# A change to a kernel

A Trainium2 kernel in Tile for eight cores. Each change is traced through the code before it is run; then its result is given, and at the end why.

## The inputs

From the reference program:

~~~python
D_MODEL = 2048
BATCH = 1
SEQ = 512
DEPTH = 1
N_META = 16
D_MIX = D_MODEL
ATTN_WIDTH = D_MIX // 2
MLSTM_WIDTH = D_MIX - ATTN_WIDTH
ATTN_HEAD_DIM = 64
ATTN_HEADS = ATTN_WIDTH // (2 * ATTN_HEAD_DIM)
ATTN_V_DIM = 2 * ATTN_HEAD_DIM
ROPE_THETA = 10000.0
Q_BLOCK = 128
PAD_LEN = Q_BLOCK - N_META
MLSTM_HEADS = 4
MLSTM_V_DIM = MLSTM_WIDTH // MLSTM_HEADS
MLSTM_QK_DIM = MLSTM_V_DIM // 2
MLSTM_CHUNK = 64
CONV_WIDTH = 4
FORGET_BIAS_INIT = 3.0
PEER_HEADS = 8
PEER_N_KEYS = 128
PEER_N_EXPERTS = PEER_N_KEYS * PEER_N_KEYS
PEER_SUB_DIM = 128
PEER_KEY_DIM = 2 * PEER_SUB_DIM
PEER_TOPK = 16
PEER_TOK_BLOCK = 128
EPS = 1e-6
NEG = -1e30
IN_SIZES = (
    ATTN_HEADS * 2 * ATTN_HEAD_DIM,
    ATTN_HEADS * 2 * ATTN_HEAD_DIM,
    ATTN_HEADS * ATTN_V_DIM,
    MLSTM_HEADS * MLSTM_QK_DIM,
    MLSTM_HEADS * MLSTM_QK_DIM,
    MLSTM_HEADS * MLSTM_V_DIM,
    MLSTM_HEADS * MLSTM_V_DIM,
    MLSTM_HEADS,
    MLSTM_HEADS,
)
IN_COLS = sum(IN_SIZES)
def setup_float32(seed: int = 0) -> dict:
    key = jax.random.key(0)
    ks = jax.random.split(key, 18)
    f32 = jnp.float32
    nrm = lambda k, shape, scale: scale * jax.random.normal(k, shape, f32)
    return {
        'x': nrm(ks[0], (BATCH, SEQ, D_MODEL), 1.0),
        'meta_tokens': nrm(ks[1], (N_META, D_MODEL), 1.0),
        'norm_mix_w': 1.0 + nrm(ks[2], (DEPTH, D_MODEL), 0.02),
        'w_in': nrm(ks[3], (DEPTH, D_MODEL, IN_COLS), D_MODEL ** -0.5),
        'attn_lambda_qk': nrm(ks[4], (DEPTH, 4, ATTN_HEAD_DIM), 0.1),
        'attn_subln_w': 1.0 + nrm(ks[5], (DEPTH, ATTN_V_DIM), 0.02),
        'mlstm_conv_w': nrm(ks[6], (DEPTH, CONV_WIDTH, 2 * MLSTM_HEADS * MLSTM_QK_DIM), CONV_WIDTH ** -0.5),
        'mlstm_conv_b': nrm(ks[7], (DEPTH, 2 * MLSTM_HEADS * MLSTM_QK_DIM), 0.02),
        'mlstm_i_b': nrm(ks[8], (DEPTH, MLSTM_HEADS), 0.1),
        'mlstm_f_b': FORGET_BIAS_INIT + nrm(ks[9], (DEPTH, MLSTM_HEADS), 0.5),
        'mlstm_norm_w': 1.0 + nrm(ks[10], (DEPTH, MLSTM_WIDTH), 0.02),
        'w_out': nrm(ks[11], (DEPTH, D_MIX, D_MODEL), D_MIX ** -0.5),
        'norm_ffn_w': 1.0 + nrm(ks[12], (DEPTH, D_MODEL), 0.02),
        'peer_w_q': nrm(ks[13], (DEPTH, D_MODEL, PEER_HEADS * PEER_KEY_DIM), D_MODEL ** -0.5),
        'peer_sub_keys': nrm(ks[14], (DEPTH, PEER_HEADS, 2, PEER_N_KEYS, PEER_SUB_DIM), PEER_SUB_DIM ** -0.5),
        'peer_u': nrm(ks[15], (DEPTH, PEER_N_EXPERTS, D_MODEL), D_MODEL ** -0.5),
        'peer_v': nrm(ks[16], (DEPTH, PEER_N_EXPERTS, D_MODEL), D_MODEL ** -0.5),
        'norm_final_w': 1.0 + nrm(ks[17], (D_MODEL,), 0.02),
    }
def setup_float32(seed=0):
    import zlib
    import numpy as np
    out = dict(_drawn_inputs(seed))
    spreads = {}
    factors = {'norm_mix_w': 2.743,
     'attn_lambda_qk': 8.0,
     'attn_subln_w': 5.126,
     'mlstm_conv_b': 8.0,
     'mlstm_i_b': 64.0,
     'mlstm_norm_w': 8.0,
     'norm_ffn_w': 8.0,
     'peer_w_q': 6.42,
     'peer_sub_keys': 6.43,
     'peer_u': 7.066,
     'peer_v': 6.408,
     'norm_final_w': 8.004}
    for name, (base, spread) in spreads.items():
        noise = np.random.default_rng([zlib.crc32(name.encode()), seed]).standard_normal(out[name].shape)
        drawn = base * np.exp(spread * noise) if base else spread * noise
        out[name] = __import__('jax').numpy.asarray(drawn.astype(out[name].dtype))
    for name, factor in factors.items():
        out[name] = (out[name] * factor).astype(out[name].dtype)
    return out
def setup_inputs():
    return {k: jnp.asarray(v).astype(jnp.bfloat16) for k, v in setup_float32(0).items()}
~~~

## The kernel

This version passes the check below. Parts that the changes do not touch are left out, as marked.

~~~python
import math
import ml_dtypes
import numpy as np
import concourse.bass as bass
import concourse.tile as tile
from concourse import mybir
from concourse.kernels.custom_comms.mesh import (
    tile_mesh_allgather_device,
    tile_mesh_alltoall_device,
    tile_mesh_reducescatter_device,
)
F = mybir.dt.float32
B = mybir.dt.bfloat16
H = mybir.dt.float16
U32 = mybir.dt.uint32
AF = mybir.ActivationFunctionType
ALU = mybir.AluOpType
AX = mybir.AxisListType
RG = [list(range(8))]
EPS = 1e-6
ALL = ("core_a", "core_b", "hbm")
def input_shard_spec():
    return {
        "peer_w_q": (None, None, ALL),
        "peer_sub_keys": (None, ALL, None, None, None),
        "peer_u": (None, ALL, None),
        "peer_v": (None, ALL, None),
        "mlstm_norm_w": (None, ALL),
        "mlstm_i_b": (None, ("core_a", "core_b")),
        "mlstm_f_b": (None, ("core_a", "core_b")),
    }
def _tables():
# ... lines 33 to 36 left out
    rot = np.zeros((128, 128), np.float32)
# ... lines 38 to 46 left out
    lut = np.tile(np.arange(16, dtype=np.float32)[None, :], (16, 1)).reshape(1, 256).repeat(128, 0)
# ... lines 48 to 52 left out
def kernel(tc, ins, outs, dbg=None):
    nc = tc.nc
    te, ve, se, ge, sy = nc.tensor, nc.vector, nc.scalar, nc.gpsimd, nc.sync
    ftab, iot = _tables()
    d_f = nc.inline_tensor(ftab, name="c_ftab")
    d_iot = nc.inline_tensor(iot, name="c_iot")
    x1d = nc.dram_tensor("x1d", [64, 2048], H)
    pid = nc.partition_id()
    hd = pid // 2
    AO, BO, CO = 0, 65536, 131072
    NB = {"z": 3, "tp": 2, "at": 3}
    with (
        tc.tile_pool(name="big", bufs=1) as big,
        tc.tile_pool(name="ps", bufs=1, space=bass.MemoryType.PSUM) as psp,
    ):
        cnt = [0]
        def sb(name, shape, dt, off):
            cnt[0] += 1
            return big.tile(list(shape), dt, name=name, offset=off, tag=f"{name}_{cnt[0]}")
        def ps(kind, dt=F):
            n = 512 if dt == F else 1024
            cnt[0] += 1
            return psp.tile([128, n], dt, name=f"ps{cnt[0]}", tag=kind, bufs=NB[kind])
        alt = [0]
        def acc():
            alt[0] += 1
            return ps("z" if alt[0] % 2 else "at")
        cur = [0]
        def bump(name, shape, dt):
            n = int(np.prod(shape[1:])) * mybir.dt.size(dt)
            n = (n + 31) // 32 * 32
            t = sb(name, shape, dt, cur[0])
            cur[0] += n
            return t
        def rsqrt(dst, src, scale):
            se.activation(dst, src, AF.Sqrt, bias=epsT[0:dst.shape[0]], scale=scale)
            ve.reciprocal(dst, dst)
        C2 = CO + 12288
        TOP = 212800
        PERS = TOP - 4608
        cur[0] = PERS
        identF = bump("identF", [128, 128], F)
        identB = bump("identB", [128, 128], B)
        identH = bump("identH", [128, 128], H)
        blk = bump("blk", [128, 128], F)
        onesF = bump("onesF", [128, 128], F)
        onesB = bump("onesB", [128, 128], B)
        vT = bump("vT", [128, 48], F)
# ... lines 101 to 105 left out
        assert cur[0] <= TOP, cur[0] - TOP
        def tiny(name, n, dt=F):
            return bump(name, [128, n], dt)
        winQ = sb("winQ", [128, 16, 256], B, AO)
        xlo = sb("xlo", [128, 16, 528], H, AO + 8192)
        winM = sb("winM", [128, 16, 256], B, AO + 25088)
        winG = sb("winG", [128, 16, 2], B, AO + 33280)
        xhi = sb("xhi", [128, 16, 528], H, AO + 33344)
        winN = sb("winN", [128, 16, 384], B, AO + 50240)
        diag = [sb(f"dg{i}", [128, 4, 128], H, AO + 62528 + 1024 * i) for i in range(2)]
        lamt = sb("lamt", [128, 256], B, AO + 64576)
        xnp = [sb(f"xn{p}", [128, 4, 512], B, BO + 4096 * p) for p in range(4)]
        xm = sb("xm", [16, 2048], B, BO + 16384)
        vecA = sb("vecA", [16, 128], B, BO + 20480)
        vec = sb("vec", [48, 128], B, BO + 20736)
        ftmp = sb("ftmp", [128, 128], F, BO + 21248)
        xmt = sb("xmt", [128, 16, 16], F, BO + 21760)
        cur[0] = C2
        rsbc = bump("rsbc", [128, 528], F)
        rcos = bump("rcos", [128, 528], F)
        rsin = bump("rsin", [128, 528], F)
        rotm = bump("rotm", [128, 128], F)
        zr = [bump(f"zr{i}", [128, 528], F) for i in range(2)]
        ra = bump("ra", [128, 528], F)
        cmT = bump("cmT", [128, 128], F)
        mpre = [bump(f"mpre{i}", [128, 532], H) for i in range(2)]
        qr = bump("qr", [128, 528], F)
        kr = bump("kr", [128, 528], F)
        Z2 = bump("Z2", [2, 528], F)
        rcy0 = sb("rcy0", [128, 528], F, AO + 22592)
        rcy1 = ra
        rowS = bump("rowS", [1, 528], F)
        rowM = sb("rowM", [1, 528], F, C2 + 4224)
        rowI = sb("rowI", [1, 528], F, AO + 20480)
        rowC = sb("rowC", [1, 528], F, C2 + 2112)
        vmhi = bump("vmhi", [128, 5, 258], H)
        vmlo = bump("vmlo", [128, 5, 256], H)
        osig = bump("osig", [128, 4, 128], F)
        subw = bump("subw", [128, 128], F)
        subB = bump("subB", [128, 128], B)
        mnw = bump("mnw", [128, 128], B)
        m16 = [bump(f"m16{i}", [128, 528], H) for i in range(2)]
        Pt = [bump(f"P{i}", [128, 2, 528], H) for i in range(2)]
        At = [bump(f"A{i}", [128, 528], H) for i in range(4)]
        ATt = [bump(f"AT{i}", [128, 5, 128], H) for i in range(2)]
        Wt = [bump(f"W{i}", [128, 512], F) for i in range(2)]
        dgm = bump("dgm", [128, 4, 128], F)
        SW = bump("SW", [128, 5, 512], H)
        mix = bump("mix", [128, 4, 260], F)
        junk = bump("junk", [128, 512], B)
        gb = bump("gb", [1, 4], F)
        gbB = bump("gbB", [1, 4], B)
        ssqp = bump("ssqp", [128, 5, 4], F)
        rs5 = tiny("rs5", 8)
        nrs = tiny("nrs", 8)
        ccol = tiny("ccol", 8)
        emt = tiny("emt", 4)
        lam = tiny("lam", 4)
# ... lines 164 to 170 left out
        x3 = x2.rearrange("(t p) d -> p t d", p=128)
        w2 = ins["w_in"][0].rearrange("(k p) c -> p k c", p=128)
        cw = ins["mlstm_conv_w"][0]
        se.dma_start(identF[:], d_f[:, 1184:1312])
        se.dma_start(vecA[:], ins["norm_mix_w"][0].rearrange("(k p) -> k p", p=128))
        for p in range(4):
            sy.dma_start(xnp[p][:], x3[:, :, p * 512:(p + 1) * 512])
            kk = slice(p * 4, p * 4 + 4)
            sy.dma_start(winQ[:, kk, 0:128], w2[:, kk, bass.ds(pid * 128, 128)])
            sy.dma_start(winQ[:, kk, 128:256], w2[:, kk, bass.ds(1024 + pid * 128, 128)])
        sy.dma_start(xm[:], ins["meta_tokens"][:, :])
        sy.dma_start(winG[:, :, 0:1], w2[:, :, bass.ds(6144 + hd, 1)])
        sy.dma_start(winG[:, :, 1:2], w2[:, :, bass.ds(6148 + hd, 1)])
        sy.dma_start(rcos[:], d_f[:, 0:528])
        sy.dma_start(rsin[:], d_f[:, 528:1056])
        sy.dma_start(rotm[:], d_f[:, 1056:1184])
        sy.dma_start(gbB[:, 0:1], ins["mlstm_i_b"][:, :])
        sy.dma_start(gbB[:, 1:2], ins["mlstm_f_b"][:, :])
        sy.dma_start(vec[0:16], ins["norm_ffn_w"][0].rearrange("(k p) -> k p", p=128))
        sy.dma_start(vec[16:20], cw[:, bass.ds(hd * 128, 128)])
        sy.dma_start(vec[20:24], cw[:, bass.ds(512 + hd * 128, 128)])
        sy.dma_start(vec[24:25], ins["mlstm_conv_b"][:, bass.ds(hd * 128, 128)])
        sy.dma_start(vec[25:26], ins["mlstm_conv_b"][:, bass.ds(512 + hd * 128, 128)])
        sy.dma_start(ftmp[:], d_f[:, 1504:1632])
        for tile_, lst in ((winM, ((3072 + hd * 128, 0), (3584 + hd * 128, 128))),
                           (winN, ((2048 + pid * 128, 0), (4096 + pid * 128, 128), (5120 + pid * 128, 256)))):
            for src, dst in lst:
                for hf in range(2):
                    kk = slice(hf * 8, hf * 8 + 8)
                    sy.dma_start(tile_[:, kk, dst:dst + 128], w2[:, kk, bass.ds(src, 128)])
        sy.dma_start(cmT[:], d_f[:, 1888:2016])
        sy.dma_start(lamt[:], ins["attn_lambda_qk"][:, :, :].flatten().partition_broadcast(128))
        sy.dma_start(subB[:], ins["attn_subln_w"][0].partition_broadcast(128))
        sy.dma_start(mnw[:], ins["mlstm_norm_w"][0].partition_broadcast(128))
        sy.dma_start(blk[:], d_f[:, 1376:1504])
        sy.dma_start(lut[:], d_f[:, 1632:1888])
        ve.tensor_copy(identB[:], identF[:])
        pv = ps("tp", B)
        te.transpose(pv[:, 0:16], vecA[:], identB[0:16, 0:16])
        ve.tensor_copy(vT[:, 0:16], pv[:, 0:16])
        ve.tensor_copy(identH[:], identF[:])
        ve.memset(onesF[:], 1.0)
        ve.memset(onesB[:], 1.0)
        ve.memset(epsT[:], EPS)
        ve.memset(ssqp[:], 0.0)
        ge.memset(vmhi[:, 4], 0.0)
        ge.memset(vmlo[:, 4], 0.0)
        ge.memset(vmhi[:, :, 256:258], 1.0)
        ge.memset(SW[:, 4], 0.0)
        for i in range(2):
            ge.memset(ATt[i][:, 4], 0.0)
            ge.memset(mpre[i][:, 0:3], 0.0)
        ge.memset(mix[:, :, 257:260], 0.0)
        def xtrans(k):
            p, kk = divmod(k, 4)
            px = ps("tp", B)
            for t in range(4):
                te.transpose(px[:, t * 128:t * 128 + 128], xnp[p][:, t, kk * 128:(kk + 1) * 128], identB[:])
            se.activation(xhi[:, k, 16:528], px[:, 0:512], AF.Copy, scale=vT[:, k:k + 1])
            ve.scalar_tensor_tensor(xlo[:, k, 16:528], px[:, 0:512], vT[:, k:k + 1], xhi[:, k, 16:528], ALU.mult, ALU.subtract)
            t = kk
            se.activation(junk[:], xnp[p][:, t], AF.Square, accum_out=ssqp[:, t, p:p + 1])
        zq, zk = ps("z"), ps("z")
        xtrans(0)
        for k in range(17):
            if k < 15:
                xtrans(k + 1)
            for off, z in ((0, zq), (128, zk)):
                if k < 16:
                    te.matmul(z[:], winQ[:, k, off:off + 128], xhi[:, k, 16:528], start=k == 0, stop=False)
                if k > 0:
                    te.matmul(z[:], winQ[:, k - 1, off:off + 128], xlo[:, k - 1, 16:528], start=False, stop=k == 16)
        pv = ps("tp", B)
        te.transpose(pv[:, 0:26], vec[0:26, :], identB[0:26, 0:26])
        ve.tensor_copy(vT[:, 16:42], pv[:, 0:26])
        pxm = ps("tp", B)
        for k in range(16):
            te.transpose(pxm[:, k * 16:k * 16 + 16], xm[:, k * 128:(k + 1) * 128], identB[0:16, 0:16])
        for p in range(4):
            se.activation(junk[0:16], xm[:, p * 512:(p + 1) * 512], AF.Square, accum_out=ssqp[0:16, 4, p:p + 1])
        ve.tensor_tensor(xmt[:], pxm[:, 0:256].rearrange("p (k t) -> p k t", k=16), vT[:, 0:16, None].to_broadcast([128, 16, 16]), ALU.mult)
        ve.tensor_copy(xhi[:, :, 0:16], xmt[:])
        ve.tensor_tensor(xlo[:, :, 0:16], xmt[:], xhi[:, :, 0:16], ALU.subtract)
        ve.tensor_reduce(rs5[:, 0:5], ssqp[:], AX.X, ALU.add)
        rsqrt(rs5[:, 0:5], rs5[:, 0:5], 1.0 / 2048)
        for t in range(4):
            ve.tensor_scalar(ra[:, 16 + t * 128:144 + t * 128], identF[:], rs5[:, t:t + 1], None, ALU.mult)
        ve.tensor_scalar(ra[:, 0:16], identF[:, 0:16], rs5[:, 4:5], None, ALU.mult)
        se.copy(zr[0][:, 16:528], zq[:])
        se.copy(zr[1][:, 16:528], zk[:])
        pgx, pgm, km = ps("at"), ps("tp"), ps("at")
        for i, src in ((0, xhi), (1, xlo)):
            for k in range(16):
                te.matmul(pgx[0:2, :], winG[:, k], src[:, k, 16:528], start=i == 0 and k == 0, stop=i == 1 and k == 15)
        for i, src in ((0, xhi), (1, xlo)):
            for k in range(16):
                te.matmul(pgm[0:2, 0:16], winG[:, k], src[:, k, 0:16], start=i == 0 and k == 0, stop=i == 1 and k == 15)
        for k in range(16):
            te.matmul(km[:, 0:16], winQ[:, k, 128:256], xhi[:, k, 0:16], start=k == 0, stop=False)
            te.matmul(km[:, 0:16], winQ[:, k, 128:256], xlo[:, k, 0:16], start=False, stop=k == 15)
        pb, pb2 = ps("tp"), ps("tp")
        for t in range(4):
            te.matmul(pb[:, t * 128:(t + 1) * 128], onesF[:], ra[:, 16 + t * 128:144 + t * 128], start=True, stop=True)
        te.matmul(pb2[:, 0:16], onesF[:], ra[:, 0:16], start=True, stop=True)
        se.copy(zr[1][:, 0:16], km[:, 0:16])
        se.copy(rsbc[:, 16:528], pb[:])
        se.copy(rsbc[:, 0:16], pb2[:, 0:16])
        prq, prk = ps("at"), ps("at")
        te.matmul(prq[:], rotm[:], zr[0][:, 16:528], start=True, stop=True)
        te.matmul(prk[:], rotm[:], zr[1][:, 16:528], start=True, stop=True)
        prm = ps("tp")
        te.matmul(prm[:, 0:16], rotm[:], zr[1][:, 0:16], start=True, stop=True)
        ve.tensor_tensor(rcos[:, 16:528], rcos[:, 16:528], pb[:], ALU.mult)
        ve.tensor_tensor(rsin[:, 16:528], rsin[:, 16:528], pb[:], ALU.mult)
        ve.tensor_tensor(rcos[:, 0:16], rcos[:, 0:16], pb2[:, 0:16], ALU.mult)
        ve.tensor_tensor(rsin[:, 0:16], rsin[:, 0:16], pb2[:, 0:16], ALU.mult)
        ve.tensor_tensor(Z2[:, 16:528], pgx[0:2, :], rsbc[0:2, 16:528], ALU.mult)
        ve.tensor_tensor(Z2[:, 0:16], pgm[0:2, 0:16], rsbc[0:2, 0:16], ALU.mult)
        for i, (pr, dst) in enumerate(((prq, qr), (prk, kr))):
            ve.tensor_tensor(ra[:, 16:528], pr[:], rsin[:, 16:528], ALU.mult)
            if i:
                ve.tensor_tensor(ra[:, 0:16], prm[:, 0:16], rsin[:, 0:16], ALU.mult)
            n0 = 0 if i else 16
            ve.tensor_tensor(dst[:, n0:], zr[i][:, n0:], rcos[:, n0:], ALU.mult)
            ve.tensor_tensor(dst[:, n0:], dst[:, n0:], ra[:, n0:], ALU.add)
        ve.tensor_copy(cmB[:], ftmp[:])
        ve.tensor_copy(gb[:, 0:1], gbB[:, 0:1])
        ve.tensor_scalar(gb[:, 1:2], gbB[:, 1:2], -1.0, None, ALU.mult)
        pfx, pfm = ps("at"), ps("tp")
        te.matmul(pfx[0:1, :], identF[0:2, 1:2], Z2[:, 16:528], start=True, stop=True)
        te.matmul(pfm[0:1, 0:16], identF[0:2, 1:2], Z2[:, 0:16], start=True, stop=True)
        se.activation(rowS[:, 16:528], pfx[0:1, :], AF.Softplus, scale=-1.0, bias=gb[:, 1:2])
        se.activation(rowS[:, 0:16], pfm[0:1, 0:16], AF.Softplus, scale=-1.0, bias=gb[:, 1:2])
        neglam = lam[:, 3:4]
        def scores(t):
            nx = (t + 1) * 128
            P, Z = Pt[t % 2], Zs[t]
            segs = [(0, 16 + nx)] if t < 3 else [(0, 400), (400, 528)]
            banks = {}
            def raw(c):
                cs = slice(c * 64, c * 64 + 64)
                for si in reversed(range(len(segs))):
                    lo, hi = segs[si]
                    banks[c, si] = ps("at")
                    te.matmul(banks[c, si][:, 0:hi - lo], qr[cs, 16 + t * 128:144 + t * 128], kr[cs, lo:hi], start=True, stop=si != len(segs) - 1)
            def soft(c):
                mx = mxs[t][c]
                last = len(segs) - 1
                n = segs[last][1] - segs[last][0]
                te.matmul(banks[c, last][:, n - 128:n], identB[:], cmB[:], start=False, stop=True)
                for si, (lo, hi) in enumerate(segs):
                    ve.tensor_reduce(mx[:, si:si + 1], banks[c, si][:, 0:hi - lo], AX.X, ALU.max)
                if last:
                    ve.tensor_tensor(mx[:, 0:1], mx[:, 0:1], mx[:, 1:2], ALU.max)
                ve.tensor_scalar(mx[:, 2:3], mx[:, 0:1], -0.125, None, ALU.mult)
                for si, (lo, hi) in enumerate(segs):
                    se.activation(P[:, c, lo:hi], banks[c, si][:, 0:hi - lo], AF.Exp, bias=mx[:, 2:3], scale=0.125,
                                  accum_out=Z[:, 2 * c + si:2 * c + si + 1])
                if last:
                    ve.tensor_tensor(Z[:, 2 * c:2 * c + 1], Z[:, 2 * c:2 * c + 1], Z[:, 2 * c + 1:2 * c + 2], ALU.add)
            def fin():
                rz, A_ = rzs[t], At[t]
                ve.reciprocal(rz[:], Z[:, 0:4:2])
                ve.tensor_tensor(rz[:, 1:2], rz[:, 1:2], neglam, ALU.mult)
                n = 144 + t * 128
                ve.tensor_scalar(P[:, 1, 0:n], P[:, 1, 0:n], rz[:, 1:2], None, ALU.mult)
                ve.scalar_tensor_tensor(A_[:, 0:n], P[:, 0, 0:n], rz[:, 0:1], P[:, 1, 0:n], ALU.mult, ALU.add)
            return raw, soft, fin
        po = []
        def atrans(t):
            A_, AT = At[t], ATt[t % 2]
            pt = ps("tp", H)
            te.transpose(pt[:, 512:640], A_[:, 0:128], identH[:])
            for j in range(t + 1):
                te.transpose(pt[:, j * 128:(j + 1) * 128], A_[:, 16 + j * 128:144 + j * 128], identH[:])
            se.copy(AT[0:16, 4], pt[0:16, 512:640])
            se.copy(AT[:, 0:t + 1], pt[:, 0:t * 128 + 128].rearrange("p (j q) -> p j q", q=128))
        def pvmm(t):
            if not po:
                po.append(ps("z"))
            ts_ = slice(t * 128, (t + 1) * 128)
            AT = ATt[t % 2]
            for n_, j in enumerate([4] + list(range(t + 1))):
                te.matmul(po[0][:, ts_], AT[:, j], vmhi[:, j, 0:128], start=n_ == 0, stop=False)
                te.matmul(po[0][:, ts_], AT[:, j], vmlo[:, j, 0:128], start=False, stop=n_ == t + 1)
            se.activation(junk[:, 0:128], po[0][:, ts_], AF.Square, accum_out=ssa[:, t:t + 1])
        def ztile(off):
            a, b = ps("z"), ps("tp")
            for k in range(16):
                te.matmul(a[:], winM[:, k, off:off + 128], xhi[:, k, 16:528], start=k == 0, stop=k == 15)
            for k in range(16):
                te.matmul(b[:, 0:16], winM[:, k, off:off + 128], xhi[:, k, 0:16], start=k == 0, stop=k == 15)
            return a, b
        def conv(i):
            th, y = zr[i], (rcy0, rcy1)[i]
            a = ps("z")
            for j in range(4):
                te.matmul(a[:], diag[i][:, j], mpre[i][:, 16 + j:528 + j], start=j == 0, stop=j == 3)
            n0 = 16
            if i:
                n0 = 0
                b = ps("tp")
                for j in range(4):
                    te.matmul(b[:, 0:16], diag[i][:, j], mpre[i][:, j:16 + j], start=j == 0, stop=j == 3)
                se.activation(th[:, 0:16], b[:, 0:16], AF.Tanh, scale=0.5, bias=nrs[:, 5:6])
                se.activation(y[:, 0:16], b[:, 0:16], AF.Identity, bias=vT[:, 41:42])
            se.activation(th[:, 16:528], a[:], AF.Tanh, scale=0.5, bias=nrs[:, 4 + i:5 + i])
            se.activation(y[:, 16:528], a[:], AF.Identity, bias=vT[:, 40 + i:41 + i])
            ve.scalar_tensor_tensor(m16[i][:, n0:528], th[:, n0:528], 1.0, y[:, n0:528], ALU.add, ALU.mult)
        def mevac(i, a, b):
            mp = mpre[i]
            ve.tensor_tensor(mp[:, 19:531], a[:], rsbc[:, 16:528], ALU.mult)
            ve.tensor_tensor(mp[:, 3:19], b[:, 0:16], rsbc[:, 0:16], ALU.mult)
        mob = []
        def nmo(t):
            if not mob:
                mob.append(ps("z"))
            a = mob[0][:, t * 128:(t + 1) * 128]
            for k in range(16):
                te.matmul(a, xhi[:, k, 16 + t * 128:144 + t * 128], winN[:, k, 256:384], start=k == 0, stop=k == 15)
            se.activation(osig[:, t], a, AF.Tanh, scale=nrs[:, t:t + 1])
            ve.scalar_tensor_tensor(osig[:, t], osig[:, t], 1.0, mnw[:], ALU.add, ALU.mult)
        def nv(t):
            a = ps("z")
            w = slice(0, 128) if t == 4 else slice(16 + t * 128, 144 + t * 128)
            for k in range(16):
                te.matmul(a[:, 0:256], xhi[:, k, w], winN[:, k, 0:256], start=k == 0, stop=k == 15)
            n = 16 if t == 4 else 128
            rr = rs5[0:n, t:t + 1]
            se.activation(vmhi[0:n, t, 0:256], a[0:n, 0:256], AF.Copy, scale=rr)
            ve.scalar_tensor_tensor(vmlo[0:n, t], a[0:n, 0:256], rr, vmhi[0:n, t, 0:256], ALU.mult, ALU.subtract)
        def swtile(st):
            ns, c0 = (16, 0) if st == 4 else (128, st * 128)
            N = 512 - c0
            W = Wt[st % 2]
            bias = ccol[0:ns, st:st + 1]
            if st == 4:
                se.activation(W[0:16, :], rsbc[0:16, 16:528], AF.Exp, bias=bias)
            else:
                se.activation(W[:, 0:128], dgm[:, st], AF.Exp, bias=bias)
                if N > 128:
                    se.activation(W[:, 128:N], rsbc[:, c0 + 144:528], AF.Exp, bias=bias)
            pq = ps("at")
            kcol = slice(0, 128) if st == 4 else slice(16 + c0, 144 + c0)
            te.matmul(pq[:, 0:N], m16[1][:, kcol], m16[0][:, 16 + c0:528], start=True, stop=True)
            ve.scalar_tensor_tensor(SW[0:ns, st, c0:512], pq[0:ns, 0:N], 0.25 * 128.0 ** -0.5, W[0:ns, 0:N], ALU.mult, ALU.mult)
        def numer(t):
            pn = ps("at")
            ts_ = slice(t * 128, (t + 1) * 128)
            for n_, s in enumerate([4] + list(range(t + 1))):
                te.matmul(pn[:, 0:129], SW[:, s, ts_], vmhi[:, s, 128:257], start=n_ == 0, stop=False)
                te.matmul(pn[:, 0:128], SW[:, s, ts_], vmlo[:, s, 128:256], start=False, stop=n_ == t + 1)
            den = dens[t]
            ve.tensor_scalar(den[:], pn[:, 128:129], -1.0, emt[:, t:t + 1], ALU.mult, ALU.max)
            ve.tensor_tensor(den[:], den[:], pn[:, 128:129], ALU.max)
            ve.reciprocal(den[:], den[:])
            se.activation(junk[:, 128:256], pn[:, 0:128], AF.Square, scale=den[:], accum_out=mix[:, t, 256:257])
            ve.scalar_tensor_tensor(mix[:, t, 128:256], pn[:, 0:128], den[:], osig[:, t], ALU.mult, ALU.mult)
        for i in range(2):
            for j in range(4):
                ve.tensor_scalar(diag[i][:, j], identF[:], vT[:, 32 + 4 * i + j:33 + 4 * i + j], None, ALU.mult)
        ve.tensor_scalar(nrs[:, 0:4], rs5[:, 0:4], 0.5, None, ALU.mult)
        ve.tensor_scalar(mnw[:], mnw[:], 0.5, None, ALU.mult)
        ve.tensor_scalar(nrs[:, 4:6], vT[:, 40:42], 0.5, None, ALU.mult)
        ve.tensor_scalar(subw[:], subB[:], 0.8, None, ALU.mult)
        l4 = lamt[:].rearrange("p (a b d) -> p a b d", a=2, b=2)
        lprod = ftmp[:].rearrange("p (a d) -> p a d", a=2)
        ve.tensor_tensor(lprod, l4[:, :, 0], l4[:, :, 1], ALU.mult)
        ve.tensor_reduce(lam[:, 0:2], lprod, AX.X, ALU.add)
        se.activation(lam[:, 0:2], lam[:, 0:2], AF.Exp)
        ve.tensor_tensor(lam[:, 2:3], lam[:, 1:2], lam[:, 0:1], ALU.subtract)
        ve.tensor_scalar(neglam, lam[:, 2:3], -0.2, None, ALU.add)
        wout = [sb(f"wout{k}", [128, 2048], B, BO + 4096 * k) for k in range(16)]
        wo = ins["w_out"][0].rearrange("(k p) c -> k p c", p=128)
        for k in list(range(7, 16)) + list(range(7)):
            sy.dma_start(wout[k][:], wo[k])
        uslot = [4, 5, 6, 7, 8, 9, 10, 11, 12, 13, 14, 15, 0, 1, 2, 3]
        uT = [sb(f"uT{e}", [128, 16, 128], B, AO + 4096 * uslot[e]) for e in range(16)]
        stage = [CO, CO + 4096, CO + 8192, AO, AO + 4096, AO + 8192, AO + 12288, CO, CO + 4096, CO + 8192,
                 AO + 61440, AO, AO + 4096, AO + 8192, AO + 12288, CO]
        u3 = ins["peer_u"][0].rearrange("(e p) d -> e p d", p=128)
        uss = {}
        def uload(e):
            us = sb(f"us{e}", [128, 2048], B, stage[e])
            sy.dma_start(us[:], u3[e])
            uss[e] = us
        rot = [0]
        def utrans(e, engs):
            us = uss.pop(e)
            for hf in range(2):
                rot[0] += 1
                pu = ps(("z", "at")[rot[0] % 2], B)
                for k in range(8):
                    kk = hf * 8 + k
                    te.transpose(pu[:, k * 128:(k + 1) * 128], us[:, kk * 128:(kk + 1) * 128], identB[:])
                dst = uT[e][:, hf * 8:hf * 8 + 8]
                src = pu[:].rearrange("p (k e) -> p k e", k=8)
                if engs[hf] == "a":
                    se.copy(dst, src)
                else:
                    ve.tensor_copy(dst, src)
            if e == 0:
                uload(7)
        for e in range(7):
            uload(e)
        with tc.manual_schedule(engines={mybir.EngineType.PE}):
            mqa = ztile(0)
            mevac(0, *mqa)
            ve.tensor_tensor_scan(rowM[:], onesF[0:1, 0:1].to_broadcast([1, 528]), rowS[:], 0.0, ALU.mult, ALU.add)
            ve.scalar_tensor_tensor(rowC[:], Z2[0:1, :], gb[:, 0:1], rowM[:], ALU.add, ALU.add)
            ve.tensor_tensor_scan(rowI[:], rowC[:], rowC[:], -3.0e38, ALU.max, ALU.max)
            ve.tensor_tensor(rowS[:], rowM[:], rowI[:], ALU.subtract)
            ve.tensor_scalar(rowM[:], rowI[:], -1.0, None, ALU.mult)
            mka = ztile(128)
            mevac(1, *mka)
            def both(t):
                raw, soft, fin = scores(t)
                raw(0)
                raw(1)
                nmo(t)
                soft(0)
                soft(1)
                fin()
            both(0)
            nv(4)
            both(1)
            conv(0)
            conv(1)
            both(2)
            pc = ps("tp")
            one1 = onesF[0:1, 0:1]
            for t in range(4):
                sl = slice(16 + t * 128, 144 + t * 128)
                te.matmul(pc[:, t:t + 1], rowC[:, sl], one1, start=True, stop=True)
                te.matmul(pc[:, 5 + t:6 + t], rowS[:, sl], one1, start=True, stop=True)
            te.matmul(pc[0:16, 4:5], rowC[:, 0:16], one1, start=True, stop=True)
            Mb = ps("z")
            te.matmul(Mb[:], onesF[0:1, :], rowM[:, 16:528], start=True, stop=True)
# ... lines 509 to 523 left out
            fin()
            se.activation(emt[:], emt[:], AF.Exp)
            swtile(1)
            swtile(2)
            swtile(3)
            se.activation(lam[:, 0:1], emt[:, 0:1], AF.Sqrt)
            atrans(0)
            nv(2)
            pvmm(0)
# ... lines 533 to 538 left out
            pvmm(2)
            atrans(3)
            numer(2)
            utrans(0, "vv")
            pvmm(3)
            numer(3)
        rsqrt(ssa[:], ssa[:], 1.0 / 128)
# ... lines 546 to 567 left out
        for aa in range(4):
            sy.dma_start(xpad[aa * 16:(aa + 1) * 16], xr[bass.ds(pid, 1), aa].rearrange("r j d -> (r j) d"))
        tile_mesh_alltoall_device(tc, mixr[:], mix[:], "R (S j) a f -> S (a j) R f", replica_groups=RG)
        hold = sy.dma_start(scr[:], mixr[0:1, 7, 0:16])
        with tc.issue_after(hold.ins):
            sy.dma_start(keyN[:], ins["peer_sub_keys"][0, 0].rearrange("s n d -> n s d"))
            for e in range(8, 16):
                uload(e)
            sy.dma_start(wq[:], ins["peer_w_q"][0].rearrange("(k p) c -> p k c", p=128))
        with tc.manual_schedule(engines={mybir.EngineType.PE}):
            for e in range(1, 6):
                utrans(e, "av")
            ve.tensor_tensor(rsm[:], mixr[:, 0::2, 256], mixr[:, 1::2, 256], ALU.add)
            rsqrt(rsm[:], rsm[:], 1.0 / 256)
            for h in range(4):
                blk_ = mixr[:, 2 * h:2 * h + 2, 128:256]
                if h % 2:
                    se.activation(blk_, blk_, AF.Copy, scale=rsm[:, h:h + 1])
                else:
                    ve.tensor_scalar(blk_, blk_, rsm[:, h:h + 1], None, ALU.mult)
            def mixtrans(hf):
                pm_ = ps("at")
                for r in range(8):
                    te.transpose(pm_[:, r * 64:(r + 1) * 64], mixr[:, r, hf * 128:(hf + 1) * 128], identF[0:64, 0:64])
                src = pm_[:].rearrange("p (k t) -> p k t", k=8)
                hi = mixT[:, hf * 8:hf * 8 + 8, 0:64]
                se.copy(hi, src)
                ve.tensor_tensor(mixT[:, hf * 8:hf * 8 + 8, 64:128], src, hi, ALU.subtract)
            pss = ps("tp")
# ... lines 597 to 637 left out
                pr = ps("tp", H)
# ... lines 639 to 641 left out
            pk = ps("tp", B)
# ... lines 643 to 676 left out
        hold = sy.dma_start(scr2[:], h2[1][0:1, 7, 7, 0:16])
# ... lines 678 to 681 left out
        def h2k(k):
            return h2v[k // 8][:, k % 8]
# ... lines 684 to 690 left out
        def u_mm(e):
            pa = acc()
            for k in range(16):
                te.matmul(pa[:], uT[e][:, k], h2k(k), start=k == 0, stop=k == 15)
            se.activation(Aact[:, e], pa[:], AF.Gelu)
        for hf in range(2):
            pz = ps("tp")
# ... lines 698 to 702 left out
        NEGB = -3.0e38
# ... lines 704 to 737 left out
        def exchange(pr):
            for tt in range(2):
                pp = ps("tp")
                for c in range(3):
                    te.transpose(pp[0:16, c * 128:(c + 1) * 128], pck[:, tt, c], identF[:])
                se.copy(rt[:, :, :, tt].rearrange("k s c j -> k c s j"), pp[0:16, 0:384].rearrange("k (c s j) -> k c s j", c=3, s=8))
            tile_mesh_alltoall_device(tc, rta[pr][:].rearrange("p c a j -> p (c a j)"), rt[:].rearrange("k s c a j -> k s (c a j)"),
                                      "R k S f -> S (R k) f", replica_groups=RG)
# ... lines 746 to 753 left out
                pg = ps("tp")
# ... lines 755 to 758 left out
        def gmul(t, e0, e1):
            a = Aact[:, e0:e1, t * 128:(t + 1) * 128].rearrange("p e (r j) -> p e r j", j=16)
            g = Gs[t][:].rearrange("p r (i j) -> p i r j", j=16)
            ve.tensor_tensor(a, a, g[:, e0:e1], ALU.mult)
# ... lines 763 to 806 left out
        def final_a(t):
            ve.tensor_tensor(fo[t][:], rsx[t][:], x1r[:, t], ALU.add)
            s1 = s12[t][:, 0:1]
            se.activation(jk2[:], fo[t][:], AF.Square, accum_out=s1)
        def final_b(t):
            s1, s2 = s12[t][:, 0:1], s12[t][:, 1:2]
            pf2 = ps("tp")
# ... lines 814 to 851 left out
~~~

## The check

Each version is built for the chip and then run in the instruction-level simulator with its race detector on. The run must end, and the outputs must be finite and agree with the reference within bounds. A version can fail by a data race, a semaphore race, a deadlock, NaN or inf, wrong values, a read of memory that it has not written, or a refusal by the build. The simulator fills memory that was never written with NaN and refuses most reads of bytes that still belong to an earlier tile. Tile gives a tile its slot at its first write; tiles of one tag take their slots in the order in which the code first writes them, while other ready work may be reordered; a deadlock over slots is found when the kernel is built.

## Change 1, to the kernel above

~~~diff
--- before.py
+++ after.py
@@ -108,11 +108,12 @@
             return bump(name, [128, n], dt)
         winQ = sb("winQ", [128, 16, 256], B, AO)
         xlo = sb("xlo", [128, 16, 528], H, AO + 8192)
-        winM = sb("winM", [128, 16, 256], B, AO + 25088)
-        winG = sb("winG", [128, 16, 2], B, AO + 33280)
+        winM = sb("winM", [128, 16, 128], B, AO + 25088)
+        winG = sb("winG", [128, 16, 8], B, AO + 29184)
         xhi = sb("xhi", [128, 16, 528], H, AO + 33344)
         winN = sb("winN", [128, 16, 384], B, AO + 50240)
-        diag = [sb(f"dg{i}", [128, 4, 128], H, AO + 62528 + 1024 * i) for i in range(2)]
+        diag = sb("diag", [128, 4, 128], H, AO + 62528)
+        mAll = sb("mAll", [128, 8, 528], H, AO + 16384)
         lamt = sb("lamt", [128, 256], B, AO + 64576)
         xnp = [sb(f"xn{p}", [128, 4, 512], B, BO + 4096 * p) for p in range(4)]
         xm = sb("xm", [16, 2048], B, BO + 16384)
@@ -128,15 +129,15 @@
         zr = [bump(f"zr{i}", [128, 528], F) for i in range(2)]
         ra = bump("ra", [128, 528], F)
         cmT = bump("cmT", [128, 128], F)
-        mpre = [bump(f"mpre{i}", [128, 532], H) for i in range(2)]
+        mpre = bump("mpre", [128, 532], H)
         qr = bump("qr", [128, 528], F)
         kr = bump("kr", [128, 528], F)
-        Z2 = bump("Z2", [2, 528], F)
-        rcy0 = sb("rcy0", [128, 528], F, AO + 22592)
-        rcy1 = ra
+        ZA = bump("ZA", [8, 528], F)
+        Zg = bump("Zg", [8, 64], F)
+        sel8 = bump("sel8", [8, 2], F)
         rowS = bump("rowS", [1, 528], F)
         rowM = sb("rowM", [1, 528], F, C2 + 4224)
-        rowI = sb("rowI", [1, 528], F, AO + 20480)
+        rowI = bump("rowI", [1, 528], F)
         rowC = sb("rowC", [1, 528], F, C2 + 2112)
         vmhi = bump("vmhi", [128, 5, 258], H)
         vmlo = bump("vmlo", [128, 5, 256], H)
@@ -144,7 +145,7 @@
         subw = bump("subw", [128, 128], F)
         subB = bump("subB", [128, 128], B)
         mnw = bump("mnw", [128, 128], B)
-        m16 = [bump(f"m16{i}", [128, 528], H) for i in range(2)]
+        m16 = bump("m16", [128, 528], H)
         Pt = [bump(f"P{i}", [128, 2, 528], H) for i in range(2)]
         At = [bump(f"A{i}", [128, 528], H) for i in range(4)]
         ATt = [bump(f"AT{i}", [128, 5, 128], H) for i in range(2)]
@@ -179,20 +180,20 @@
             sy.dma_start(winQ[:, kk, 0:128], w2[:, kk, bass.ds(pid * 128, 128)])
             sy.dma_start(winQ[:, kk, 128:256], w2[:, kk, bass.ds(1024 + pid * 128, 128)])
         sy.dma_start(xm[:], ins["meta_tokens"][:, :])
-        sy.dma_start(winG[:, :, 0:1], w2[:, :, bass.ds(6144 + hd, 1)])
-        sy.dma_start(winG[:, :, 1:2], w2[:, :, bass.ds(6148 + hd, 1)])
+        sy.dma_start(winG[:], w2[:, :, 6144:6152])
+        sy.dma_start(sel8[:, 0:1], d_f[0:8, bass.ds(1184 + hd, 1)])
+        sy.dma_start(sel8[:, 1:2], d_f[0:8, bass.ds(1188 + hd, 1)])
         sy.dma_start(rcos[:], d_f[:, 0:528])
         sy.dma_start(rsin[:], d_f[:, 528:1056])
         sy.dma_start(rotm[:], d_f[:, 1056:1184])
         sy.dma_start(gbB[:, 0:1], ins["mlstm_i_b"][:, :])
         sy.dma_start(gbB[:, 1:2], ins["mlstm_f_b"][:, :])
         sy.dma_start(vec[0:16], ins["norm_ffn_w"][0].rearrange("(k p) -> k p", p=128))
-        sy.dma_start(vec[16:20], cw[:, bass.ds(hd * 128, 128)])
-        sy.dma_start(vec[20:24], cw[:, bass.ds(512 + hd * 128, 128)])
-        sy.dma_start(vec[24:25], ins["mlstm_conv_b"][:, bass.ds(hd * 128, 128)])
-        sy.dma_start(vec[25:26], ins["mlstm_conv_b"][:, bass.ds(512 + hd * 128, 128)])
+        mcol = (pid % 2) * 512 + hd * 128
+        sy.dma_start(vec[16:20], cw[:, bass.ds(mcol, 128)])
+        sy.dma_start(vec[20:21], ins["mlstm_conv_b"][:, bass.ds(mcol, 128)])
         sy.dma_start(ftmp[:], d_f[:, 1504:1632])
-        for tile_, lst in ((winM, ((3072 + hd * 128, 0), (3584 + hd * 128, 128))),
+        for tile_, lst in ((winM, ((3072 + mcol, 0),)),
                            (winN, ((2048 + pid * 128, 0), (4096 + pid * 128, 128), (5120 + pid * 128, 256)))):
             for src, dst in lst:
                 for hf in range(2):
@@ -219,7 +220,7 @@
         ge.memset(SW[:, 4], 0.0)
         for i in range(2):
             ge.memset(ATt[i][:, 4], 0.0)
-            ge.memset(mpre[i][:, 0:3], 0.0)
+        ge.memset(mpre[:, 0:3], 0.0)
         ge.memset(mix[:, :, 257:260], 0.0)
         def xtrans(k):
             p, kk = divmod(k, 4)
@@ -241,8 +242,8 @@
                 if k > 0:
                     te.matmul(z[:], winQ[:, k - 1, off:off + 128], xlo[:, k - 1, 16:528], start=False, stop=k == 16)
         pv = ps("tp", B)
-        te.transpose(pv[:, 0:26], vec[0:26, :], identB[0:26, 0:26])
-        ve.tensor_copy(vT[:, 16:42], pv[:, 0:26])
+        te.transpose(pv[:, 0:21], vec[0:21, :], identB[0:21, 0:21])
+        ve.tensor_copy(vT[:, 16:37], pv[:, 0:21])
         pxm = ps("tp", B)
         for k in range(16):
             te.transpose(pxm[:, k * 16:k * 16 + 16], xm[:, k * 128:(k + 1) * 128], identB[0:16, 0:16])
@@ -258,13 +259,16 @@
         ve.tensor_scalar(ra[:, 0:16], identF[:, 0:16], rs5[:, 4:5], None, ALU.mult)
         se.copy(zr[0][:, 16:528], zq[:])
         se.copy(zr[1][:, 16:528], zk[:])
-        pgx, pgm, km = ps("at"), ps("tp"), ps("at")
-        for i, src in ((0, xhi), (1, xlo)):
-            for k in range(16):
-                te.matmul(pgx[0:2, :], winG[:, k], src[:, k, 16:528], start=i == 0 and k == 0, stop=i == 1 and k == 15)
-        for i, src in ((0, xhi), (1, xlo)):
-            for k in range(16):
-                te.matmul(pgm[0:2, 0:16], winG[:, k], src[:, k, 0:16], start=i == 0 and k == 0, stop=i == 1 and k == 15)
+        pgx, km = ps("tp"), ps("at")
+        mine = bass.ds(pid * 64 + 16, 64)
+        for n0, w in ((0, mine), (64, slice(0, 16))):
+            n1 = 64 if n0 == 0 else 80
+            for i, src in ((0, xhi), (1, xlo)):
+                for k in range(16):
+                    te.matmul(pgx[0:8, n0:n1], winG[:, k], src[:, k, w], start=i == 0 and k == 0, stop=i == 1 and k == 15)
+        se.copy(Zg[:], pgx[0:8, 0:64])
+        tile_mesh_allgather_device(tc, ZA[:, 16:528].rearrange("p (r t) -> p r t", r=8), Zg[:], "R p t -> S p R t", replica_groups=RG)
+        ve.tensor_copy(ZA[:, 0:16], pgx[0:8, 64:80])
         for k in range(16):
             te.matmul(km[:, 0:16], winQ[:, k, 128:256], xhi[:, k, 0:16], start=k == 0, stop=False)
             te.matmul(km[:, 0:16], winQ[:, k, 128:256], xlo[:, k, 0:16], start=False, stop=k == 15)
@@ -284,8 +288,6 @@
         ve.tensor_tensor(rsin[:, 16:528], rsin[:, 16:528], pb[:], ALU.mult)
         ve.tensor_tensor(rcos[:, 0:16], rcos[:, 0:16], pb2[:, 0:16], ALU.mult)
         ve.tensor_tensor(rsin[:, 0:16], rsin[:, 0:16], pb2[:, 0:16], ALU.mult)
-        ve.tensor_tensor(Z2[:, 16:528], pgx[0:2, :], rsbc[0:2, 16:528], ALU.mult)
-        ve.tensor_tensor(Z2[:, 0:16], pgm[0:2, 0:16], rsbc[0:2, 0:16], ALU.mult)
         for i, (pr, dst) in enumerate(((prq, qr), (prk, kr))):
             ve.tensor_tensor(ra[:, 16:528], pr[:], rsin[:, 16:528], ALU.mult)
             if i:
@@ -296,11 +298,22 @@
         ve.tensor_copy(cmB[:], ftmp[:])
         ve.tensor_copy(gb[:, 0:1], gbB[:, 0:1])
         ve.tensor_scalar(gb[:, 1:2], gbB[:, 1:2], -1.0, None, ALU.mult)
-        pfx, pfm = ps("at"), ps("tp")
-        te.matmul(pfx[0:1, :], identF[0:2, 1:2], Z2[:, 16:528], start=True, stop=True)
-        te.matmul(pfm[0:1, 0:16], identF[0:2, 1:2], Z2[:, 0:16], start=True, stop=True)
-        se.activation(rowS[:, 16:528], pfx[0:1, :], AF.Softplus, scale=-1.0, bias=gb[:, 1:2])
-        se.activation(rowS[:, 0:16], pfm[0:1, 0:16], AF.Softplus, scale=-1.0, bias=gb[:, 1:2])
+        def gaterows():
+            pfx, pix, pfm = ps("at"), ps("at"), ps("tp")
+            ve.tensor_tensor(ZA[:], ZA[:], rsbc[0:8, :], ALU.mult)
+            te.matmul(pfx[0:1, :], sel8[:, 1:2], ZA[:, 16:528], start=True, stop=True)
+            te.matmul(pfm[0:1, 0:16], sel8[:, 1:2], ZA[:, 0:16], start=True, stop=True)
+            te.matmul(pix[0:1, :], sel8[:, 0:1], ZA[:, 16:528], start=True, stop=True)
+            te.matmul(pfm[0:1, 16:32], sel8[:, 0:1], ZA[:, 0:16], start=True, stop=True)
+            se.activation(rowS[:, 16:528], pfx[0:1, :], AF.Softplus, scale=-1.0, bias=gb[:, 1:2])
+            se.activation(rowS[:, 0:16], pfm[0:1, 0:16], AF.Softplus, scale=-1.0, bias=gb[:, 1:2])
+            ve.tensor_scalar(rowI[:, 16:528], pix[0:1, :], gb[:, 0:1], None, ALU.add)
+            ve.tensor_scalar(rowI[:, 0:16], pfm[0:1, 16:32], gb[:, 0:1], None, ALU.add)
+            ve.tensor_tensor_scan(rowM[:], onesF[0:1, 0:1].to_broadcast([1, 528]), rowS[:], 0.0, ALU.mult, ALU.add)
+            ve.tensor_tensor(rowC[:], rowI[:], rowM[:], ALU.add)
+            ve.tensor_tensor_scan(rowI[:], rowC[:], rowC[:], -3.0e38, ALU.max, ALU.max)
+            ve.tensor_tensor(rowS[:], rowM[:], rowI[:], ALU.subtract)
+            ve.tensor_scalar(rowM[:], rowI[:], -1.0, None, ALU.mult)
         neglam = lam[:, 3:4]
         def scores(t):
             nx = (t + 1) * 128
@@ -354,33 +367,26 @@
                 te.matmul(po[0][:, ts_], AT[:, j], vmhi[:, j, 0:128], start=n_ == 0, stop=False)
                 te.matmul(po[0][:, ts_], AT[:, j], vmlo[:, j, 0:128], start=False, stop=n_ == t + 1)
             se.activation(junk[:, 0:128], po[0][:, ts_], AF.Square, accum_out=ssa[:, t:t + 1])
-        def ztile(off):
+        def mproj():
             a, b = ps("z"), ps("tp")
             for k in range(16):
-                te.matmul(a[:], winM[:, k, off:off + 128], xhi[:, k, 16:528], start=k == 0, stop=k == 15)
+                te.matmul(a[:], winM[:, k], xhi[:, k, 16:528], start=k == 0, stop=k == 15)
             for k in range(16):
-                te.matmul(b[:, 0:16], winM[:, k, off:off + 128], xhi[:, k, 0:16], start=k == 0, stop=k == 15)
-            return a, b
-        def conv(i):
-            th, y = zr[i], (rcy0, rcy1)[i]
-            a = ps("z")
+                te.matmul(b[:, 0:16], winM[:, k], xhi[:, k, 0:16], start=k == 0, stop=k == 15)
+            ve.tensor_tensor(mpre[:, 19:531], a[:], rsbc[:, 16:528], ALU.mult)
+            ve.tensor_tensor(mpre[:, 3:19], b[:, 0:16], rsbc[:, 0:16], ALU.mult)
+        def conv():
+            th, y = zr[0], ra
+            a, b = ps("z"), ps("tp")
             for j in range(4):
-                te.matmul(a[:], diag[i][:, j], mpre[i][:, 16 + j:528 + j], start=j == 0, stop=j == 3)
-            n0 = 16
-            if i:
-                n0 = 0
-                b = ps("tp")
-                for j in range(4):
-                    te.matmul(b[:, 0:16], diag[i][:, j], mpre[i][:, j:16 + j], start=j == 0, stop=j == 3)
-                se.activation(th[:, 0:16], b[:, 0:16], AF.Tanh, scale=0.5, bias=nrs[:, 5:6])
-                se.activation(y[:, 0:16], b[:, 0:16], AF.Identity, bias=vT[:, 41:42])
-            se.activation(th[:, 16:528], a[:], AF.Tanh, scale=0.5, bias=nrs[:, 4 + i:5 + i])
-            se.activation(y[:, 16:528], a[:], AF.Identity, bias=vT[:, 40 + i:41 + i])
-            ve.scalar_tensor_tensor(m16[i][:, n0:528], th[:, n0:528], 1.0, y[:, n0:528], ALU.add, ALU.mult)
-        def mevac(i, a, b):
-            mp = mpre[i]
-            ve.tensor_tensor(mp[:, 19:531], a[:], rsbc[:, 16:528], ALU.mult)
-            ve.tensor_tensor(mp[:, 3:19], b[:, 0:16], rsbc[:, 0:16], ALU.mult)
+                te.matmul(a[:], diag[:, j], mpre[:, 16 + j:528 + j], start=j == 0, stop=j == 3)
+            for j in range(4):
+                te.matmul(b[:, 0:16], diag[:, j], mpre[:, j:16 + j], start=j == 0, stop=j == 3)
+            for o, src in ((slice(0, 16), b[:, 0:16]), (slice(16, 528), a[:])):
+                se.activation(th[:, o], src, AF.Tanh, scale=0.5, bias=nrs[:, 5:6])
+                ve.tensor_scalar(y[:, o], src, vT[:, 36:37], None, ALU.add)
+            ve.scalar_tensor_tensor(m16[:], th[:], 1.0, y[:], ALU.add, ALU.mult)
+            tile_mesh_allgather_device(tc, mAll[:], m16[:], "R p n -> S p R n", replica_groups=RG)
         mob = []
         def nmo(t):
             if not mob:
@@ -412,7 +418,8 @@
                     se.activation(W[:, 128:N], rsbc[:, c0 + 144:528], AF.Exp, bias=bias)
             pq = ps("at")
             kcol = slice(0, 128) if st == 4 else slice(16 + c0, 144 + c0)
-            te.matmul(pq[:, 0:N], m16[1][:, kcol], m16[0][:, 16 + c0:528], start=True, stop=True)
+            te.matmul(pq[:, 0:N], mAll[:, bass.ds(2 * hd + 1, 1), kcol].rearrange("p o n -> p (o n)"),
+                      mAll[:, bass.ds(2 * hd, 1), 16 + c0:528].rearrange("p o n -> p (o n)"), start=True, stop=True)
             ve.scalar_tensor_tensor(SW[0:ns, st, c0:512], pq[0:ns, 0:N], 0.25 * 128.0 ** -0.5, W[0:ns, 0:N], ALU.mult, ALU.mult)
         def numer(t):
             pn = ps("at")
@@ -426,12 +433,11 @@
             ve.reciprocal(den[:], den[:])
             se.activation(junk[:, 128:256], pn[:, 0:128], AF.Square, scale=den[:], accum_out=mix[:, t, 256:257])
             ve.scalar_tensor_tensor(mix[:, t, 128:256], pn[:, 0:128], den[:], osig[:, t], ALU.mult, ALU.mult)
-        for i in range(2):
-            for j in range(4):
-                ve.tensor_scalar(diag[i][:, j], identF[:], vT[:, 32 + 4 * i + j:33 + 4 * i + j], None, ALU.mult)
+        for j in range(4):
+            ve.tensor_scalar(diag[:, j], identF[:], vT[:, 32 + j:33 + j], None, ALU.mult)
         ve.tensor_scalar(nrs[:, 0:4], rs5[:, 0:4], 0.5, None, ALU.mult)
         ve.tensor_scalar(mnw[:], mnw[:], 0.5, None, ALU.mult)
-        ve.tensor_scalar(nrs[:, 4:6], vT[:, 40:42], 0.5, None, ALU.mult)
+        ve.tensor_scalar(nrs[:, 5:6], vT[:, 36:37], 0.5, None, ALU.mult)
         ve.tensor_scalar(subw[:], subB[:], 0.8, None, ALU.mult)
         l4 = lamt[:].rearrange("p (a b d) -> p a b d", a=2, b=2)
         lprod = ftmp[:].rearrange("p (a d) -> p a d", a=2)
@@ -442,8 +448,19 @@
         ve.tensor_scalar(neglam, lam[:, 2:3], -0.2, None, ALU.add)
         wout = [sb(f"wout{k}", [128, 2048], B, BO + 4096 * k) for k in range(16)]
         wo = ins["w_out"][0].rearrange("(k p) c -> k p c", p=128)
-        for k in list(range(7, 16)) + list(range(7)):
-            sy.dma_start(wout[k][:], wo[k])
+        scrA = tiny("scrA", 16)
+        scrB = tiny("scrB", 16, H)
+        hold = sy.dma_start(scrA[0:1, :], ZA[0:1, 512:528])
+        with tc.issue_after(hold.ins):
+            for k in range(7, 15):
+                sy.dma_start(wout[k][:], wo[k])
+        def wrest():
+            hold = sy.dma_start(scrB[0:1, :], mAll[0:1, 7, 512:528])
+            with tc.issue_after(hold.ins):
+                for k in [15] + list(range(7)):
+                    sy.dma_start(wout[k][:], wo[k])
+                for e in range(7):
+                    uload(e)
         uslot = [4, 5, 6, 7, 8, 9, 10, 11, 12, 13, 14, 15, 0, 1, 2, 3]
         uT = [sb(f"uT{e}", [128, 16, 128], B, AO + 4096 * uslot[e]) for e in range(16)]
         stage = [CO, CO + 4096, CO + 8192, AO, AO + 4096, AO + 8192, AO + 12288, CO, CO + 4096, CO + 8192,
@@ -471,18 +488,8 @@
                     ve.tensor_copy(dst, src)
             if e == 0:
                 uload(7)
-        for e in range(7):
-            uload(e)
         with tc.manual_schedule(engines={mybir.EngineType.PE}):
-            mqa = ztile(0)
-            mevac(0, *mqa)
-            ve.tensor_tensor_scan(rowM[:], onesF[0:1, 0:1].to_broadcast([1, 528]), rowS[:], 0.0, ALU.mult, ALU.add)
-            ve.scalar_tensor_tensor(rowC[:], Z2[0:1, :], gb[:, 0:1], rowM[:], ALU.add, ALU.add)
-            ve.tensor_tensor_scan(rowI[:], rowC[:], rowC[:], -3.0e38, ALU.max, ALU.max)
-            ve.tensor_tensor(rowS[:], rowM[:], rowI[:], ALU.subtract)
-            ve.tensor_scalar(rowM[:], rowI[:], -1.0, None, ALU.mult)
-            mka = ztile(128)
-            mevac(1, *mka)
+            mproj()
             def both(t):
                 raw, soft, fin = scores(t)
                 raw(0)
@@ -492,10 +499,11 @@
                 soft(1)
                 fin()
             both(0)
+            conv()
+            wrest()
+            gaterows()
             nv(4)
             both(1)
-            conv(0)
-            conv(1)
             both(2)
             pc = ps("tp")
             one1 = onesF[0:1, 0:1]
@@ -526,7 +534,7 @@
             swtile(1)
             swtile(2)
             swtile(3)
-            se.activation(lam[:, 0:1], emt[:, 0:1], AF.Sqrt)
+            se.activation(lam[:, 0:1], SW[:, 3, 511:512], AF.Sqrt)
             atrans(0)
             nv(2)
             pvmm(0)
@@ -539,7 +547,6 @@
             pvmm(2)
             atrans(3)
             numer(2)
-            utrans(0, "vv")
             pvmm(3)
             numer(3)
         rsqrt(ssa[:], ssa[:], 1.0 / 128)
@@ -575,7 +582,7 @@
                 uload(e)
             sy.dma_start(wq[:], ins["peer_w_q"][0].rearrange("(k p) c -> p k c", p=128))
         with tc.manual_schedule(engines={mybir.EngineType.PE}):
-            for e in range(1, 6):
+            for e in range(6):
                 utrans(e, "av")
             ve.tensor_tensor(rsm[:], mixr[:, 0::2, 256], mixr[:, 1::2, 256], ALU.add)
             rsqrt(rsm[:], rsm[:], 1.0 / 256)
~~~

### Trace

1. The hunks, in diff order.
 - Tiles: `winM` halves to [128,16,128]; `winG` grows to 8 columns at AO+29184; one `diag`; new `mAll` at AO+16384; one `mpre`, one `m16`; `Z2`, `rcy0`, `rcy1` go; `ZA`, `Zg`, `sel8` come; `rowI` becomes a bump.
 - Loads: all 8 gate columns, two `sel8` columns, conv weights and bias by `mcol`.
 - `vec` transpose: 21 rows.
 - Gate matmuls: 64 tokens per core into `pgx` (tag "tp"), then an allgather into `ZA`.
 - `gaterows()` replaces the gate rows; `mproj()`/`conv()` replace `ztile`/`mevac`/`conv(i)`, with an allgather into `mAll`.
 - `swtile` reads `mAll` at 2*hd and 2*hd+1.
 - `diag` and `nrs` use the new `vT` columns.
 - `wout` and `us` loads split behind two holds (`scrA`, `scrB`).
 - PE order: `conv()`, `wrest()`, `gaterows()` follow `both(0)`.
 - The dummy Sqrt reads `SW[:, 3, 511:512]` in place of `emt`.
 - `utrans(0)` moves to the block after the alltoall.

2. AO bytes. `winM` is 16*128*2 = 4096: 25088 to 29184. `winG` is 256: to 29440, below `xhi` at 33344. `diag` is 1024: 62528 to 63552, below `lamt` at 64576. `mAll` is 8*528*2 = 8448: 16384 to 24832, inside `xlo` (8192 to 25088). The last reads of `xlo` are in the `pgx` and `km` loops, all before `conv()` in PE order. `us6` ends at AO+16384, just where `mAll` begins. `uT0` (slot 4), `uT1` and `uT2` overlap `mAll`, whose last read is `swtile(3)`, before the moved `utrans(0)`. No local overlap stays open.

3. Peers write remotely into `mAll`, so might one write while this core still reads `xlo`? The language's collectives carry ready signals that peers wait for, and `mAll` takes its place only once `xlo` is released. Nothing printed defeats that.

4. Bump space. Growth is Zg 256 + sel8 32 + rowI 2112 + scrA 64 + scrB 32, minus 1088 (`mpre`) and 1056 (`m16`): +352. The printed bumps from C2 = 143360 add up to 62784, reaching 206144, against PERS = 208192. That leaves 2048 for lines 164 to 170, which are not printed; their small columns plausibly fit, but the total cannot be formed.

5. Indices. For pid 5, hd = 2 and mcol = 512+256 = 768, so `winM` takes column 3840 = 3584+256, head 2's k. Even pids take q. Rank 2*hd holds q and 2*hd+1 holds k, which matches `swtile`. The last gate column is 6151, and IN_COLS = 6152. `sel8[:, 1:2]` takes identity column 4+hd, the forget gate. `vT[:, 16:37]`: 32 to 35 conv taps, 36 the bias; `diag` and `nrs[:, 5:6]` agree.

6. `pgx`: group one writes columns 0:64 to its end, then group two starts on 64:80 in the same bank. By the Trainium skill's PSUM page the second start clears bits, not data, and group one adds nothing more. Harmless.

7. `gaterows`: `rowS` = softplus(-(f+fb)), `rowM` its running sum, `rowC` = i + ib + `rowM`, then max, difference, negation. These are the removed formulas. `rowC` and `rowM` lie on `rcos` and `rsin`, last read by the rope code. It takes two "at" banks and one "tp" after `soft(0)`, `soft(1)` free theirs. `conv` takes one "z" and one "tp"; `mob` holds one "z" of three. No bank cycle.

8. Holds: `scrA` F from `ZA` F, `scrB` H from `mAll` H. `wrest` calls `uload` after its definition. Each core reaches both gathers without needing another core's later work.

9. Stage order. `stage[0]`, `stage[7]` and `stage[15]` are all CO. `us7` is loaded inside `utrans(0)`, formerly traced before `uload(8..15)`; now `us15` is traced before `us7`. Can `us15` take CO first? When `us0` is released, `us7` is free to issue, while `us15` must also follow `hold`, which waits for the alltoall. If the scheduler has already placed that hold, `us15` may win. Then `utrans(7)` waits for `us7`, `us7` for CO, and CO for `utrans(15)`, later on PE: a deadlock. `utrans(0)` needs nothing from the alltoall and comes first in its PE block, so `us7` may well win. Possible, not certain.

10. The dummy Sqrt. Before: `emt` had just passed through `AF.Exp`, so its values were not negative. Now the input is `SW[:, 3, 511:512]`. Is that column non-negative? `swtile(3)` writes `pq * (0.25*128**-0.5) * W` into columns 384:512. `W` is an exponential, hence non-negative, but `pq` is a q·k product, which can have either sign. Column 511 is the last query, after every key 384 to 511, so the causal mask removes none of the 128 partitions. Both signs are possible among the 128 values. Underflow to zero would need strong decay, and keys close to 511 decay little.

11. The Sqrt of a negative value is NaN, stored in `lam[:, 0:1]`. Is it read? `neglam` is `lam[:, 3:4]`, computed earlier; no printed line reads column 0 afterwards. The outputs therefore escape the NaN, but an instruction result on the way would not be finite. The kernel's running-max scan and `NEGB` use -3.0e38, not infinity, which is consistent with a finiteness check on intermediate values, though it does not prove one.

12. Weighing. The NaN of step 10, if the column holds a negative value, follows from the data on practically every schedule; the CO order of step 9 would be met earlier, at the build, but only on some schedules. The layout, the gate arithmetic and the gathers hold. The forecast is a non-finite value at the dummy Sqrt, with a slot deadlock as second choice.

Verdict before the run: it produces NaN or inf (chance of passing: 27 in 100).

### Result

The version deadlocked.

~~~text
concourse.bass_interp.DeadlockException: Deadlock detected!
Tile us7_1262 (needed by I-1263, InstDMACopy from kernel.py::472) is waiting for a slot of tag 'us7_237' of pool 'big' (bufs=1); live tiles on the bytes of that tag's free slots: us15_1237.
If tiles on the same bytes must be live at the same time, give one of them other bytes, for example with offset= or a larger ring window.
Core 0, ins I-1416, InstMatmult from kernel.py::482 deadlocked waiting for instruction I-1263, InstDMACopy from kernel.py::472 to complete in instruction I-1416
Core 0, ins I-1417, InstMatmult from kernel.py::482 deadlocked waiting for instruction I-1263, InstDMACopy from kernel.py::472 to complete in instruction I-1417
Core 0, ins I-1417, InstMatmult from kernel.py::482 deadlocked waiting for instruction I-1416, InstMatmult from kernel.py::482 to start in instruction I-1417
Core 0, ins I-1418, InstMatmult from kernel.py::482 deadlocked waiting for instruction I-1417, InstMatmult from kernel.py::482 to start in instruction I-1418
Core 0, ins I-1419, InstMatmult from kernel.py::482 deadlocked waiting for instruction I-1416, InstMatmult from /opt
~~~

## Trying a fix

Step 9 found it. The message's us7_1262, I-1263, waits on us15_1237 at CO: first writes keep program order, so this order is certain. I-1416 waits for us7, with utrans(15) behind it. Loading us7 before us15 suffices. Step 10's possibly negative Sqrt input is mended too.

~~~diff
--- before.py
+++ after.py
@@ -487,6 +487,4 @@
                 else:
                     ve.tensor_copy(dst, src)
-            if e == 0:
-                uload(7)
         with tc.manual_schedule(engines={mybir.EngineType.PE}):
             mproj()
@@ -535,5 +533,5 @@
             swtile(2)
             swtile(3)
-            se.activation(lam[:, 0:1], SW[:, 3, 511:512], AF.Sqrt)
+            se.activation(lam[:, 0:1], Wt[1][:, 0:1], AF.Sqrt)
             atrans(0)
             nv(2)
@@ -579,5 +577,5 @@
         with tc.issue_after(hold.ins):
             sy.dma_start(keyN[:], ins["peer_sub_keys"][0, 0].rearrange("s n d -> n s d"))
-            for e in range(8, 16):
+            for e in range(7, 16):
                 uload(e)
             sy.dma_start(wq[:], ins["peer_w_q"][0].rearrange("(k p) c -> p k c", p=128))
~~~

CO now passes from us0 to us7 to us15, the order in which utrans reads them, and utrans(0) needs nothing from the alltoall. No space is added. Wt[1] column 0 is the exponential written by swtile(3), so the Sqrt keeps its place after it and gets no negative input. What remains is risk the build never reached: the two gathers, the gate values, and left-out tiles near CO. Chance of passing: 62 in 100.

The patched version passed the check.

The run confirms that with `us7` loaded ahead of `us15` the build ends, and the patched version passes; it was not run on a chip. The patch cures the fault, but holds the `us7` load behind the alltoall and gives up that overlap; `for e in range(8)` in `wrest` is another place, which was not run. That `utrans(15)` comes after `utrans(7)` rests on left-out lines. The Sqrt hunk was not tested alone, so it is not shown to be needed.

## Why change 1 failed

Of tiles placed by offset that overlap, Tile keeps the first writes in program order, each waiting for the last use of the tiles written earlier on its bytes. That rule decides the case: readiness does not choose between `us15` and `us7`. Before the change `utrans(0)` stood in the block before the alltoall, so its `uload(7)` was traced ahead of `uload(15)`.

On a chip. The build stops while the instructions are being ordered, so no program exists and nothing reaches a chip.

The trace in hindsight. Step 9 found the real cycle, `us7`, `us15` and `CO`, then closed it as "Possible, not certain", assuming without a check that `us7` "may well win". Its claim that `us7` is free to issue when `us0` is released is false, because `us7` must also wait for the last use of `us15`. First writes keep the printed order, which the step had itself noted: `uload(15)` is traced before `uload(7)`. Comparing that order with the order in which `utrans` consumes the stages would have put the deadlock first.

Step 12 ranked the Sqrt of step 10 above it, and its claim that the `CO` order would be met only on some schedules is false, since the rule fixes that order. The build stopped before any value was computed, so whether `SW[:, 3, 511:512]` is negative was not run there, and the patched version reads `Wt[1]` instead. No run shown tells whether a NaN in `lam[:, 0:1]` would fail the check. Step 11 had itself found no later printed read of that column, and it cited no rule for the check that it inferred on intermediate values.

Step 8 passed the holds without looking at which stages sit behind them.

To carry over. When a change moves the load of a staged tile past other loads, here because `uload(7)` sits inside `utrans(0)`, list the tiles that share an offset in the order the code writes them and compare it with the order in which they are consumed; a later consumer written first can hold the bytes for ever.
